# A change to a kernel

A Trainium2 kernel in Tile. Each change is traced through the code before it is run; then its result is given, and at the end why.

## The inputs

From the reference program:

~~~python
D_MODEL = 1024
BATCH = 1
SEQ = 512
DEPTH = 2
A_HEADS = 8
A_HEAD_DIM = 64
IDX_HEADS = 8
IDX_DIM = 64
TOPK_MAX = 256
B_HEADS = 8
Q_RANK = 256
KV_RANK = 128
NOPE_DIM = 64
ROPE_DIM = 32
V_DIM = 64
ROPE_THETA = 10000.0
NUM_BUCKETS = 32
MAX_DISTANCE = 128
D_FF = 2816
CONV_WIDTH = 3
Q_BLOCK = 128
LN_EPS = 1e-5
RMS_EPS = 1e-6
DEEPNORM_ALPHA = (2 * DEPTH) ** 0.25
DEEPNORM_BETA = (8 * DEPTH) ** -0.25
A_WIDTH = A_HEADS * A_HEAD_DIM
B_WIDTH = B_HEADS * V_DIM
SPLIT_SIZES = (A_WIDTH, A_WIDTH, A_WIDTH, IDX_HEADS * IDX_DIM, IDX_DIM, IDX_HEADS,
               Q_RANK, KV_RANK, ROPE_DIM, D_MODEL, D_MODEL)
IN_WIDTH = sum(SPLIT_SIZES)
CHUNK = 64
N_A_LAYERS = DEPTH // 2
N_B_LAYERS = DEPTH - N_A_LAYERS
RET_HEADS = 8
RET_QK_DIM = D_MODEL // RET_HEADS
RET_V_DIM = 2 * RET_QK_DIM
RET_QK_WIDTH = RET_HEADS * RET_QK_DIM
RET_WIDTH = RET_HEADS * RET_V_DIM
RET_IN_WIDTH = 2 * RET_QK_WIDTH + 2 * RET_WIDTH
DIFF_HEADS = 8
DIFF_V_DIM = 2 * DIFF_HEAD_DIM
EPS = 1e-6
def setup_inputs(seed=0):
    out = dict(first_inputs(seed))
    for name, value in second_inputs(seed + 1).items():
        if name != "x":
            out[name + "_2"] = value
    return out
def setup_inputs(seed=0):
    import zlib
    import numpy as np
    out = dict(_drawn_inputs(seed))
    spreads = {}
    factors = {'rel_bias': 8.0,
     'b_ada': 4.835,
     'q_norm_g': 8.0,
     'kv_norm_g': 8.0,
     'conv_b': 8.0,
     'kv_norm_2': 3.154,
     'lam_q2_2': 25.488,
     'lam_k2_2': 200.0,
     'sub_norm_b_2': 119.314,
     'lam_k1_2': 4.104}
    for name, (base, spread) in spreads.items():
        noise = np.random.default_rng([zlib.crc32(name.encode()), seed]).standard_normal(out[name].shape)
        drawn = base * np.exp(spread * noise) if base else spread * noise
        out[name] = jnp.asarray(drawn.astype(out[name].dtype))
    for name, factor in factors.items():
        out[name] = (out[name] * factor).astype(out[name].dtype)
    return out
~~~

## The kernel

This version passes the check below. Parts that the changes do not touch are left out, as marked.

~~~python
import math
from contextlib import ExitStack
import numpy as np
import concourse.bass as bass
import concourse.tile as tile
from concourse import mybir
from concourse._compat import with_exitstack
# ... lines 8 to 13 stand in the diff
S = 512
D = 1024
KD = D // P
NT = S // P
DEPTH = 2
HEADS = 8
D_FF = 2816
NF = D_FF // P
BUCKETS = 32
TOPK = 128
ALPHA = (2 * DEPTH) ** 0.25
# ... lines 25 to 44 left out
def _constants():
# ... lines 46 to 49 left out
    tri = np.zeros((P, S), f)
    tri[:, S - P:] = np.where(r[None, :] <= r[:, None], 0.0, NEG)
    out["tri"] = tri
    blk = np.zeros((P, S), f)
# ... lines 54 to 64 left out
    dec = np.zeros((HEADS, P, S))
    e = np.arange(S)[None, :] - r[:, None]
    for h in range(HEADS):
        dec[h] = np.where(e >= 0, np.exp(np.maximum(e, 0) * gam[h]), 0.0) * (P ** -0.5)
# ... lines 69 to 78 left out
@with_exitstack
def kernel_body(ctx: ExitStack, tc: tile.TileContext, A: dict, out: bass.AP, upto=99, probe=None):
# ... lines 81 to 102 stand in the diff
    vts = nc.vector.tensor_scalar
    vtt = nc.vector.tensor_tensor
    stt = nc.vector.scalar_tensor_tensor
    def f(ap):
        return ap.bitcast(F32)
# ... lines 108 to 113 stand in the diff
        for a, b in ((0, 2), (0, 3), (1, 2)):
            for p in parts:
                nc.tensor.matmul(ps, lhsT=p[a], rhs=p[b], start=start and i == 0, stop=stop and i == n - 1)
                i += 1
    def wload(src, n=1024):
        raw = wp.tile([P, 1024], F32, tag="raw", name=nm("raw"))
        nc.sync.dma_start(raw[:, :n], src)
        hi = wp.tile([P, 1024], F32R, tag="hi", name=nm("hi"))
        lo = wp.tile([P, 1024], F32R, tag="lo", name=nm("lo"))
        split_sb(raw[:, :n], hi[:, :n], lo[:, :n])
        return hi, lo
    def proj_T(hT, w, n=P):
        ps = ps_t()
        mm3(ps[:n], [(w[0][:, k * n:(k + 1) * n], w[1][:, k * n:(k + 1) * n], hT[0][k // 4][:, k % 4, :],
                      hT[1][k // 4][:, k % 4, :]) for k in range(KD)])
        return ps
    def cload(name, src, shape, dt=F32):
# ... lines 131 to 136 left out
    tri = cload("tri", A["tri"], [P, S])
    def V(name):
        o, w = VOFF[name]
        return vec[:, o:o + w]
    ones_f = const.tile([P, P], F32, tag="ones_f", name="ones_f")
    nc.vector.memset(ones_f, 1.0)
    ones = const.tile([P, P], F32R, tag="ones", name="ones")
# ... lines 144 to 146 left out
    def rows(src, n):
        return bass.AP(tensor=src.tensor, offset=src.offset, ap=[[0, P], [1, n]])
    def rsqrt(var, eps, n, mul=1.0):
        v = s_t([P, 4])
        vts(v[:, :n], var, mul, eps, op0=ALU.mult, op1=ALU.add)
        r = s_t([P, 4])
        nc.gpsimd.tensor_tensor(r[:, :n], v[:, :n], mhalf[:, :n], op=ALU.pow)
        return r
# ... lines 155 to 206 stand in the diff
            for a, b, hT in outs:
                hf = m_t([P, 4, P])
                for k in range(4):
                    c = q * 4 + k
                    if b is None:
                        vts(hf[:, k, :], ps[:, k, :], a[:, c:c + 1], None, op0=ALU.mult)
                    else:
                        vts(hf[:, k, :], ps[:, k, :], a[:, c:c + 1], b[:, c:c + 1], op0=ALU.mult, op1=ALU.add)
                split_sb(hf, hT[0][q][:, :, cols], hT[1][q][:, :, cols])
    def new_hT():
        return [b_t(), b_t()], [b_t(), b_t()]
    def position_tables():
# ... lines 219 to 224 left out
        rel = m_t()
# ... lines 226 to 232 left out
        for turn, add in ((0.25, math.pi / 2), (0.0, 0.0)):
# ... lines 234 to 248 left out
    bias_d = dram.tile([HEADS, S, S], F32, name="bias_d")
    def rel_bias(rel):
        rb = V("relb")
        dl = s_t([P, 8])
        vtt(dl, rb[:, 0:8], rb[:, 8:16], op=ALU.subtract)
        vts(dl, dl, 8.0, None, op0=ALU.mult)
        dh, dr = m_t([P, 8], F32R), m_t([P, 8], F32R)
        nc.vector.tensor_copy(dh, dl)
        vtt(dr, dl, f(dh), op=ALU.subtract)
        tabs = [m_t([P, 4, P], F32R) for _ in range(2)]
        zero = m_t([P, 4, P])
        nc.vector.memset(zero, 0.0)
        for t, d in zip(tabs, (dh, dr)):
            nc.vector.tensor_copy(t, zero)
            for g in range(4):
                for q in range(4):
                    c = g * 32 + q * 8
                    nc.vector.tensor_copy(t[q * 32:(q + 1) * 32, g, c:c + 8], f(d)[q * 32:(q + 1) * 32, :])
        thr = m_t([P, P])
        for q in range(4):
            r = slice(q * 32, (q + 1) * 32)
            vts(thr[r], rel[r, q::4], small[r, 0:1], None, op0=ALU.subtract)
        for s in range(S // 16):
# ... lines 272 to 325 stand in the diff
            act(vst[g][:, tt, :, 0, :], src, AF.Copy)
            vtt(vst[g][:, tt, :, 1, :], src, f(vst[g][:, tt, :, 0, :]), op=ALU.subtract)
    def new_vst():
# ... lines 329 to 334 stand in the diff
        for o in (0, 64):
            act(ik[0][o:o + 64], ps[0:64], AF.Copy)
# ... lines 337 to 348 stand in the diff
        vtt(t1[64:80], t1[64:80], t2[64:80], op=ALU.add)
        t3, t4 = m_t(), m_t()
        vtt(t3[96:112], ms[96:112], cosr[96:112], op=ALU.mult)
# ... lines 352 to 360 stand in the diff
                r = m_t()
                act(r, ps, AF.Copy)
                raw.append(r)
            n = len(raw)
# ... lines 365 to 371 stand in the diff
                for tt in range(NT):
                    sq = m_t()
                    act(sq[:, :P], ps[:, tt, :], AF.Square, accum_out=ss[:, i * 4 + tt:i * 4 + tt + 1])
# ... lines 375 to 377 left out
            if n == 2:
                tot = s_t([P, 4])
                vtt(tot, ss[:, 0:4], ss[:, 4:8], op=ALU.add)
            rs = rsqrt(tot, RMS_EPS, 4, mul=1.0 / width)
            res = []
# ... lines 383 to 389 stand in the diff
                nf = m_t([P, NT, P])
                act(nf, ps, AF.Copy, scale=g)
                hi, lo = m_t(dt=F32R), m_t(dt=F32R)
# ... lines 393 to 396 left out
        ckv = norm_T([proj_T(hT, w)], f"kvn{l}", 128)[0]
        psq = []
        for c in (2, 3):
            w = wload(A["w_in"][l, c])
            psq.append(proj_T(hT, w))
        cq = norm_T(psq, f"qn{l}", 256)
# ... lines 403 to 408 stand in the diff
            ps = proj_T(hT, w)
            iq = m_t(dt=F32R), m_t(dt=F32R)
            act(iq[0], ps, AF.Copy)
            vtt(iq[1], ps, f(iq[0]), op=ALU.subtract)
            for h in (2 * j, 2 * j + 1):
                hr = slice((h % 2) * 64, (h % 2) * 64 + 64)
# ... lines 415 to 421 stand in the diff
                    if h == 0:
                        vts(sc[i][:, :n], r[:, :n], iw[:, i, 0:1], None, op0=ALU.mult)
                    else:
                        stt(sc[i][:, :n], r[:, :n], iw[:, i, h:h + 1], sc[i][:, :n], op0=ALU.mult, op1=ALU.add)
        sel = [tri[:, S - P:]]
        for i in range(1, NT):
            n = (i + 1) * P
            vtt(sc[i][:, i * P:n], sc[i][:, i * P:n], tri[:, S - P:], op=ALU.add)
            if probe:
                probe(f"sc{l}_{i}", sc[i][:, :n])
            for _ in range(TOPK // 8):
# ... lines 433 to 450 stand in the diff
            c = slice(j * P, (j + 1) * P)
            mm3(ps, [(wk[0][:, c], wk[1][:, c], ckv[0], ckv[1])])
            ks = []
            for o in range(2):
                k = m_t(dt=F32R), m_t(dt=F32R)
                src = ps[o * 64:o * 64 + 64]
# ... lines 457 to 469 stand in the diff
                vtt(t[64:96], ps[96:128], sinr[64:96], op=ALU.mult)
                vtt(qf[64:96], qf[64:96], t[64:96], op=ALU.add)
                q = m_t(dt=F32R), m_t(dt=F32R)
# ... lines 473 to 485 stand in the diff
                c = slice(tt * P, (tt + 1) * P)
                mm3(pv[tt], [(hT[0][hh // 2][:, (hh % 2) * 2 + k, c], hT[1][hh // 2][:, (hh % 2) * 2 + k, c],
                              w[0][:, k * S:(k + 1) * S], w[1][:, k * S:(k + 1) * S]) for k in range(2)],
                    start=hh == 0, stop=hh == 3)
        for tt in range(NT):
            v_stack(vst, pv[tt], tt)
# ... lines 492 to 499 stand in the diff
                qk.append(t)
            for o in range(2):
                h = 2 * j + o
# ... lines 503 to 554 stand in the diff
            nc.vector.bn_stats(st[:, q, :], t[q])
        mv = s_t([P, 2])
        nc.vector.bn_aggr(mv, st)
        r = rsqrt(mv[:, 1:2], eps, 1)
        for q in range(2):
            vts(t[q], t[q], mv[:, 0:1], r[:, 0:1], op0=ALU.subtract, op1=ALU.mult)
    def gain_shift(z, gB, bB):
        for q in range(2):
            vtt(z[q], z[q], gB[q], op=ALU.mult)
            vtt(z[q], z[q], bB[q], op=ALU.add)
    def affine(l, which, sh, sc):
        g, b = V(f"{which}_g{l}"), V(f"{which}_b{l}")
        a = const.tile([P, KD], F32, tag="aff_a", name=nm("aff_a"), bufs=2)
        c = const.tile([P, KD], F32, tag="aff_b", name=nm("aff_b"), bufs=2)
        stt(a, sc, 1.0, g, op0=ALU.add, op1=ALU.mult)
        stt(c, sc, 1.0, b, op0=ALU.add, op1=ALU.mult)
# ... lines 571 to 577 stand in the diff
                for q in range(2):
                    nc.tensor.matmul(pss[tt][q], lhsT=x[a][:, c], rhs=w[b][:, q * S:(q + 1) * S],
                                     start=k == 0 and n == 0, stop=k == nk - 1 and n == 2)
        for k in range(nk - tail):
            w, x = wload(src(k)), lhs(k)
            for tt in range(NT):
                go_(k, x, w, tt)
        ops = [(k, lhs(k), wload(src(k))) for k in range(nk - tail, nk)]
        for tt in range(NT):
# ... lines 587 to 622 stand in the diff
        probe("sinr", sinr)
    if upto <= 0:
        return
    for l in range(DEPTH):
        merged = mixer(l, hT, (cosr, sinr))
        if probe:
# ... lines 629 to 653 stand in the diff
            for a_ in range(2):
                ps = proj_T(hT, wload(A["w_up"][l, 2 * j + a_]))
                c = 2 * j + a_
                u = m_t()
                act(u, ps, AF.Identity, scale=cw[:, 3 * c + 2:3 * c + 3], bias=cb[:, c:c + 1])
                for d in (1, 2):
                    stt(u[:, d:], ps[:, :S - d], cw[:, 3 * c + 2 - d:3 * c + 3 - d], u[:, d:], op0=ALU.mult,
# ... lines 661 to 685 stand in the diff
        if upto <= 2 + l:
            return
    def rope_split(ps, cos, sin, half):
        t1, t2 = m_t(), m_t()
        vtt(t1, ps, cos, op=ALU.mult)
# ... lines 691 to 693 left out
        vtt(t1, t1, t2, op=ALU.add)
        hi, lo = m_t(dt=F32R), m_t(dt=F32R)
        split_sb(t1, hi, lo)
        return hi, lo
# ... lines 698 to 704 stand in the diff
        sg = [m_t([P, 2, 256]) for _ in range(2)]
        for which in range(2):
            pv = [ps_t([P, 2, 256]) for _ in range(2)]
# ... lines 708 to 714 left out
            for g in range(2):
                if which == 0:
                    act(vh[g][0], pv[g], AF.Copy)
# ... lines 718 to 735 stand in the diff
            o = po[i // 2][:, i % 2, :]
            mm3(o, [(sT[0][:, j, c], sT[1][:, j, c], vh[j // 2][0][:, j % 2, :], vh[j // 2][1][:, j % 2, :])
                    for j in range(i + 1)])
            st = s_t([P, 6])
# ... lines 740 to 746 stand in the diff
                vts(t[:, i % 2, :], po[g][:, i % 2, :], mv[:, i, 0:1], r[:, i:i + 1], op0=ALU.subtract, op1=ALU.mult)
            vtt(t, t, sg[g], op=ALU.mult)
            for i in (2 * g, 2 * g + 1):
# ... lines 750 to 759 stand in the diff
            ss = s_t([P, 2])
            for q in range(2):
                act(m_t(), ps[q], AF.Square, accum_out=ss[:, q:q + 1])
# ... lines 763 to 781 stand in the diff
    blk = const.tile([P, S], F32, tag="tri", name="blk")
    nc.sync.dma_start(blk, A["blk"])
# ... lines 784 to 787 left out
    sm = s_t([P, 2])
    nc.vector.tensor_reduce(sm, pr, axis=mybir.AxisListType.X, op=ALU.add)
    ex = s_t([P, 2])
    act(ex, sm, AF.Exp)
    nlam = const.tile([P, 1], F32, tag="lam", name="nlam")
    stt(nlam, ex[:, 1:2], -LAMBDA_INIT, ex[:, 0:1], op0=ALU.add, op1=ALU.subtract)
    subg = const.tile([P, 1], F32, tag="subg", name="subg")
    vts(subg, V("sub"), 0.5 * (1.0 - LAMBDA_INIT), None, op0=ALU.mult)
    go = [m_t() for _ in range(HEADS)]
    for h in range(HEADS):
# ... lines 798 to 804 stand in the diff
        for g in range(2):
            act(v[g][:, :, 0, :], ps[:, 2 * g:2 * g + 2, :], AF.Copy)
            vtt(v[g][:, :, 1, :], ps[:, 2 * g:2 * g + 2, :], f(v[g][:, :, 0, :]), op=ALU.subtract)
        q = rope_split(proj_T(hq, wload(A["w_b"][h, 2])), cos3[0], cos3[1], 32)
        psg = proj_T(hq, wload(A["w_b"][h, 3]))
# ... lines 810 to 862 stand in the diff
    w = w[:, cols]
    return np.ascontiguousarray(w.reshape(-1, P, w.shape[1]).transpose(1, 0, 2).reshape(P, -1))
def _layout(x):
    a = {}
    o = np.concatenate([[0], np.cumsum(_IN_W)])
    qa, ka, va, iq, ik, iw, cq, ckv, kr, ga, gb = [np.arange(o[i], o[i + 1]) for i in range(11)]
    misc = np.concatenate([ik, kr[:16], iw, iw, kr[16:], kr[16:]])
    tiles = [misc, ckv, cq[:P], cq[P:]] + [iq[j * P:(j + 1) * P] for j in range(4)]
# ... lines 871 to 876 left out
    for l in range(DEPTH):
        w = x["w_in"][l]
        part = [_cols(w, t) for t in tiles]
# ... lines 880 to 884 left out
    for h in range(HEADS):
        n, r1, r2 = np.arange(64), 64 + np.arange(16), 80 + np.arange(16)
        uq.append(h * 96 + np.concatenate([n, r1, r2, r2, r1]))
    uq = np.concatenate(uq)
# ... lines 889 to 900 stand in the diff
        for j in range(NF):
# ... lines 902 to 961 left out
~~~

## The check

Each version is built for the chip and then run in the instruction-level simulator with its race detector on. The run must end, and the outputs must be finite and agree with the reference within bounds. A version can fail by a data race, a semaphore race, a deadlock, NaN or inf, wrong values, a read of memory that it has not written, or a refusal by the build. The simulator fills memory that was never written with NaN and refuses most reads of bytes that still belong to an earlier tile. Tile gives a tile its slot at its first write; tiles of one tag take their slots in the order in which the code first writes them, while other ready work may be reordered; a deadlock over slots is found when the kernel is built.

## Change 1, to the kernel above

~~~diff
--- before.py
+++ after.py
@@ -8,6 +8,7 @@
 F32 = mybir.dt.float32
 F32R = mybir.dt.float32r
 I32 = mybir.dt.int32
+BF16 = mybir.dt.bfloat16
 AF = mybir.ActivationFunctionType
 ALU = mybir.AluOpType
 P = 128
@@ -81,22 +82,35 @@
     nc = tc.nc
     const = ctx.enter_context(tc.tile_pool(name="const", bufs=1))
     wp = ctx.enter_context(tc.tile_pool(name="wp", bufs=3))
-    big = ctx.enter_context(tc.tile_pool(name="big", bufs=10))
-    mid = ctx.enter_context(tc.tile_pool(name="mid", bufs=30))
+    big = ctx.enter_context(tc.tile_pool(name="big", bufs=8))
+    mid = ctx.enter_context(tc.tile_pool(name="mid", bufs=36))
     tiny = ctx.enter_context(tc.tile_pool(name="tiny", bufs=24))
-    psum = ctx.enter_context(tc.tile_pool(name="psum", bufs=8, space=bass.MemoryType.PSUM))
+    psum = ctx.enter_context(tc.tile_pool(name="psum", bufs=2, space=bass.MemoryType.PSUM))
     dram = ctx.enter_context(tc.tile_pool(name="dram", bufs=1, space=bass.MemoryType.DRAM))
     count = [0]
     def nm(s):
         count[0] += 1
         return f"{s}_{count[0]}"
-    def m_t(shape=(P, S), dt=F32, tag="t", bufs=None):
-        kw = {} if bufs is None else {"bufs": bufs}
-        return mid.tile(list(shape), dt, tag=tag, name=nm(tag), **kw)
+    def m_t(shape=(P, S), dt=F32):
+        return mid.tile(list(shape), dt, tag="t", name=nm("t"))
+    def d_t(shape=(P, S), dt=F32):
+        return mid.tile(list(shape), dt, tag="d", name=nm("d"), bufs=8)
+    def from_dram(src, n=S):
+        t = d_t()
+        nc.sync.dma_start(t[:, :n], src)
+        return t
+    def spill(t):
+        d = dram.tile([P, S], F32, name=nm("keep"))
+        nc.sync.dma_start(d, t)
+        return d
     def b_t(shape=(P, 4, S), dt=F32R):
         return big.tile(list(shape), dt, tag="b", name=nm("b"))
-    def ps_t(shape=(P, S)):
-        return psum.tile(list(shape), F32, tag="ps", name=nm("ps"))
+    banks = {"pj": 2, "lg": 3, "tr": 2, "po": 1}
+    def ps_t(shape=(P, S), tag="pj"):
+        return psum.tile(list(shape), F32, tag=tag, name=nm(tag), bufs=banks[tag])
+    def all_banks():
+        t = [ps_t(tag=tag) for tag in ("pj", "lg", "tr", "lg", "tr", "lg", "pj", "po")]
+        return [t[2 * i:2 * i + 2] for i in range(NT)]
     def s_t(shape):
         return tiny.tile(list(shape), F32, tag="s", name=nm("s"))
     act = nc.scalar.activation
@@ -108,6 +122,10 @@
     def split_sb(src, hi, lo):
         act(hi, src, AF.Copy)
         vtt(lo, src, f(hi), op=ALU.subtract)
+    def split_new(src):
+        hi, lo = m_t(dt=F32R), m_t(dt=F32R)
+        split_sb(src, hi, lo)
+        return hi, lo
     def mm3(ps, parts, start=True, stop=True):
         n = 3 * len(parts)
         i = 0
@@ -155,52 +173,52 @@
     silu_c = const.tile([P, KD], F32, tag="silu_c", name="silu_c")
     act(silu_c, V("c"), AF.Silu)
     mod = {}
-    def mod_acc(l, i):
-        hi, lo = [], []
+    def mod_acc(l, i, early=False):
         acc = [m_t(), m_t()]
         for k in range(KD):
-            raw = wp.tile([P, 1024], F32, tag="raw", name=nm("raw"))
-            nc.sync.dma_start(raw, A["w_ada"][l, k * P:(k + 1) * P, i * D:(i + 1) * D])
+            src = A["w_ada"][l, k * P:(k + 1) * P, i * D:(i + 1) * D]
+            if early:
+                raw = wp.tile([P, 1024], F32, tag="raw", name=nm("raw"))
+                nc.sync.dma_start(raw, src)
+                part = [raw[:, q * S:(q + 1) * S] for q in range(2)]
+            else:
+                part = [mid.tile([P, S], F32, tag="ada", name=nm("ada"), bufs=2) for q in range(2)]
+                for q in range(2):
+                    nc.sync.dma_start(part[q], src[:, q * S:(q + 1) * S])
             for q in range(2):
-                s = raw[:, q * S:(q + 1) * S]
                 if k == 0:
-                    vts(acc[q], s, silu_c[:, 0:1], None, op0=ALU.mult)
+                    vts(acc[q], part[q], silu_c[:, 0:1], None, op0=ALU.mult)
                 else:
-                    stt(acc[q], s, silu_c[:, k:k + 1], acc[q], op0=ALU.mult, op1=ALU.add)
-        for q in range(2):
-            h, w = m_t(dt=F32R), m_t(dt=F32R)
-            split_sb(acc[q], h, w)
-            hi.append(h)
-            lo.append(w)
-        return hi, lo
-    def mod_cols(l, i):
-        hi, lo = mod_acc(l, i)
+                    stt(acc[q], part[q], silu_c[:, k:k + 1], acc[q], op0=ALU.mult, op1=ALU.add)
+        return [split_new(t) for t in acc]
+    def mod_cols(l, i, early=False):
+        acc = mod_acc(l, i, early)
         ps = ps_t([P, KD, 2])
         for k in range(KD):
             c = slice((k % 4) * P, (k % 4 + 1) * P)
-            nc.tensor.matmul(ps[:, k, :], lhsT=hi[k // 4][:, c], rhs=ones[:, :2], start=True, stop=False)
-            nc.tensor.matmul(ps[:, k, :], lhsT=lo[k // 4][:, c], rhs=ones[:, :2], start=False, stop=True)
+            for a in range(2):
+                nc.tensor.matmul(ps[:, k, :], lhsT=acc[k // 4][a][:, c], rhs=ones[:, :2], start=a == 0, stop=a == 1)
         r = const.tile([P, KD], F32, tag=f"mod{i}", name=nm("mod"))
         vtt(r, ps[:, :, 0], V(f"b_ada{l}")[:, i * KD:(i + 1) * KD], op=ALU.add)
         return r
-    def mod_rows(l, i, scale):
-        hi, lo = mod_acc(l, i)
-        r = []
+    def mod_row(l, i, scale):
+        acc = mod_acc(l, i)
+        d = dram.tile([1, D], F32, name=nm("row"))
         for q in range(2):
-            brow = m_t()
+            brow = mid.tile([P, S], F32, tag="ada", name=nm("ada"), bufs=2)
             o = i * D + q * S
             nc.sync.dma_start(brow[0:1, :], A["b_ada"][l:l + 1, o:o + S])
             ps = ps_t()
-            nc.tensor.matmul(ps, lhsT=ones_f[0:1, :], rhs=brow[0:1, :], start=True, stop=False)
-            nc.tensor.matmul(ps, lhsT=ones, rhs=hi[q], start=False, stop=False)
-            nc.tensor.matmul(ps, lhsT=ones, rhs=lo[q], start=False, stop=True)
+            for a in range(2):
+                nc.tensor.matmul(ps[0:2], lhsT=ones[:, :2], rhs=acc[q][a], start=a == 0, stop=a == 1)
             g = m_t()
-            act(g, ps, AF.Copy, scale=scale)
-            r.append(g)
-        return r
+            vtt(g[0:1], ps[0:1], brow[0:1], op=ALU.add)
+            vts(g[0:1], g[0:1], scale, None, op0=ALU.mult)
+            nc.sync.dma_start(d[0:1, q * S:(q + 1) * S], g[0:1])
+        return d[0]
     def to_T(z, tt, outs):
         for q in range(2):
-            ps = ps_t([P, 4, P])
+            ps = ps_t([P, 4, P], "tr")
             for k in range(4):
                 nc.tensor.transpose(ps[:, k, :], z[q][:, k * P:(k + 1) * P], ident)
             cols = slice(tt * P, (tt + 1) * P)
@@ -272,54 +290,63 @@
             n = (s // 8 + 1) * P
             ps = ps_t()
             for g in range(4):
-                m = m_t(dt=F32R)
+                m = d_t(dt=F32R)
                 vts(m[:, :n], rel[:, :n], thr[:, s * 4 + g:s * 4 + g + 1], None, op0=ALU.is_le)
                 for i in range(2):
                     nc.tensor.matmul(ps[:, :n], lhsT=tabs[i][:, g, :], rhs=m[:, :n], start=g == 0 and i == 0,
                                      stop=g == 3 and i == 1)
-            o = m_t()
+            o = d_t()
             act(o[:, :n], ps[:, :n], AF.Copy)
             dst = bass.AP(tensor=bias_d.tensor, offset=bias_d.offset + s * 16 * S,
                           ap=[[S, 16], [S * S, HEADS], [1, n]])
             nc.sync.dma_start(dst, o[:, :n])
-    def softmax_rows(ps, mask, n, scale):
-        l = m_t()
+    def softmax_rows(ps, mask, n, scale, l=None):
+        l = m_t() if l is None else l
         mx = s_t([P, 1])
         nc.vector.tensor_tensor_reduce(l[:, :n], ps[:, :n], mask, scale=-scale, scalar=3e38, op0=ALU.add,
                                        op1=ALU.min, accum_out=mx)
-        p = m_t()
         sm = s_t([P, 1])
-        act(p[:, :n], l[:, :n], AF.Exp, bias=mx, scale=-1.0, accum_out=sm)
-        return p, sm
+        act(l[:, :n], l[:, :n], AF.Exp, bias=mx, scale=-1.0, accum_out=sm)
+        return l, sm
     def recip(x):
         r = s_t([P, 1])
         nc.vector.reciprocal(r, x)
         return r
+    def new_pT():
+        return [[[m_t([P, 2, 256], F32R) for _ in range(2)] for _ in range(g + 1)] for g in range(2)]
     def p_to_T(p, i, pT):
-        ps = ps_t([P, 4, P])
+        ps = ps_t([P, 4, P], "tr")
         for j in range(i + 1):
             nc.tensor.transpose(ps[:, j, :], p[:, j * P:(j + 1) * P], ident)
-        dst = [t[:, :i + 1, i * P:(i + 1) * P] for t in pT]
-        act(dst[0], ps[:, :i + 1, :], AF.Copy)
-        vtt(dst[1], ps[:, :i + 1, :], f(dst[0]), op=ALU.subtract)
+        c = slice((i % 2) * P, (i % 2 + 1) * P)
+        for g in range(i // 2 + 1):
+            m = min(2, i + 1 - 2 * g)
+            hi, lo = [t[:, :m, c] for t in pT[i // 2][g]]
+            src = ps[:, 2 * g:2 * g + m, :]
+            act(hi, src, AF.Copy)
+            vtt(lo, src, f(hi), op=ALU.subtract)
     def attention(q, k, vst, h, mask, scale, y):
-        pT = b_t(), b_t()
-        for i in range(NT):
-            n = (i + 1) * P
-            ps = ps_t()
-            c = slice(i * P, n)
-            mm3(ps[:, :n], [(q[0][:, c], q[1][:, c], k[0][:, :n], k[1][:, :n])])
-            p, sm = softmax_rows(ps, mask(i), n, scale)
-            vts(p[:, :n], p[:, :n], recip(sm), None, op0=ALU.mult)
-            p_to_T(p, i, pT)
-        ps = ps_t()
-        for st in range(NT):
-            for a in range(2):
-                nc.tensor.matmul(ps[:, st * P:], lhsT=vst[:, st, h % 4, :, :], rhs=pT[a][:, st, st * P:],
-                                 start=st == 0 and a == 0, stop=st == NT - 1 and a == 1)
+        po = ps_t(tag="po")
+        for g in range(2):
+            pT = [[m_t([P, 2, 256], F32R) for _ in range(2)] for _ in range(g + 1)]
+            for i in (2 * g, 2 * g + 1):
+                n = (i + 1) * P
+                ps = ps_t(tag="lg")
+                c = slice(i * P, n)
+                mm3(ps[:, :n], [(q[0][:, c], q[1][:, c], k[0][:, :n], k[1][:, :n])])
+                m = mask(i)
+                p, sm = softmax_rows(ps, m[0], n, scale, m[1])
+                vts(p[:, :n], p[:, :n], recip(sm), None, op0=ALU.mult)
+                p_to_T(p, i, {i // 2: pT})
+            for st in range(2 * g + 2):
+                o = P if st == 2 * g + 1 else 0
+                for a in range(2):
+                    nc.tensor.matmul(po[:, g * 256 + o:(g + 1) * 256], lhsT=vst[:, st, h % 4, :, :],
+                                     rhs=pT[st // 2][a][:, st % 2, o:], start=st == 0 and a == 0,
+                                     stop=st == 2 * g + 1 and a == 1)
         t = m_t()
-        act(t[0:64], ps[64:128], AF.Copy)
-        vtt(y[(h % 2) * 64:(h % 2) * 64 + 64], ps[0:64], t[0:64], op=ALU.add)
+        act(t[0:64], po[64:128], AF.Copy)
+        vtt(y[(h % 2) * 64:(h % 2) * 64 + 64], po[0:64], t[0:64], op=ALU.add)
     def v_stack(vst, ps, tt):
         for g in range(2):
             src = ps[:, g * 256:(g + 1) * 256].rearrange("p (h d) -> p h d", h=4)
@@ -329,6 +356,8 @@
         return [b_t([P, 4, 4, 2, 64]) for _ in range(2)]
     def mixer(l, hT, tabs):
         cosr, sinr = tabs
+        if probe:
+            probe("@misc", None)
         w = wload(A["w_in"][l, 0])
         ps = proj_T(hT, w)
         ik = m_t(dt=F32R), m_t(dt=F32R)
@@ -337,12 +366,11 @@
             vtt(ik[1][o:o + 64], ps[0:64], f(ik[0][o:o + 64]), op=ALU.subtract)
         ms = m_t()
         act(ms[64:128], ps[64:128], AF.Copy)
-        psw = ps_t([P, NT, 32])
+        psw = ps_t([P, NT, 32], "tr")
         for tt in range(NT):
             nc.tensor.transpose(psw[:, tt, :], ms[64:96, tt * P:(tt + 1) * P], ident[64:96, 64:96])
         iw = const.tile([P, NT, 8], F32, tag="iw", name=nm("iw"))
         vts(iw, psw[:, :, 16:24], HEADS ** -0.5, None, op0=ALU.mult)
-        kr = m_t(dt=F32R), m_t(dt=F32R)
         t1, t2 = m_t(), m_t()
         vtt(t1[64:80], ms[64:80], cosr[64:80], op=ALU.mult)
         vtt(t2[64:80], ps[96:112], sinr[64:80], op=ALU.mult)
@@ -352,9 +380,10 @@
         vtt(t4[96:112], ps[64:80], sinr[96:112], op=ALU.mult)
         vtt(t3[96:112], t3[96:112], t4[96:112], op=ALU.add)
         nc.sync.dma_start(t1[80:96], t3[96:112])
-        split_sb(t1[64:96], kr[0][64:96], kr[1][64:96])
-        if probe:
-            probe(f"kr{l}", f(kr[0][64:96]))
+        kr = cosr[0:32].bitcast(F32R), cosr[32:64].bitcast(F32R)
+        split_sb(t1[64:96], kr[0], kr[1])
+        if probe:
+            probe(f"kr{l}", f(kr[0]))
         def norm_T(psl, gname, width):
             raw = []
             for ps in psl:
@@ -365,7 +394,7 @@
             rT = []
             ss = s_t([P, 4 * n])
             for i, r in enumerate(raw):
-                ps = ps_t([P, NT, P])
+                ps = ps_t([P, NT, P], "tr")
                 for tt in range(NT):
                     nc.tensor.transpose(ps[:, tt, :], r[:, tt * P:(tt + 1) * P], ident)
                 o = m_t([P, NT, P])
@@ -383,7 +412,7 @@
             for i, o in enumerate(rT):
                 for tt in range(NT):
                     vts(o[:, tt, :], o[:, tt, :], rs[:, tt:tt + 1], None, op0=ALU.mult)
-                ps = ps_t([P, NT, P])
+                ps = ps_t([P, NT, P], "tr")
                 for tt in range(NT):
                     nc.tensor.transpose(ps[:, tt, :], o[:, tt, :], ident)
                 g = V(gname)[:, i:i + 1]
@@ -403,6 +432,8 @@
         if probe:
             probe(f"ckv{l}", f(ckv[0]))
             probe(f"cq{l}", f(cq[0][0]))
+        if probe:
+            probe("@idx", None)
         sc = [None] + [m_t() for _ in range(3)]
         for j in range(4):
             w = wload(A["w_in"][l, 4 + j])
@@ -415,7 +446,7 @@
                 for i in range(1, NT):
                     n = (i + 1) * P
                     c = slice(i * P, n)
-                    ps = ps_t()
+                    ps = ps_t(tag="lg")
                     mm3(ps[:, :n], [(iq[0][hr, c], iq[1][hr, c], ik[0][hr, :n], ik[1][hr, :n])])
                     r = m_t()
                     act(r[:, :n], ps[:, :n], AF.Relu, scale=0.125)
@@ -433,18 +464,29 @@
                 m8 = s_t([P, 8])
                 nc.vector.max(m8, sc[i][:, :n])
                 nc.vector.match_replace(sc[i][:, :n], m8, sc[i][:, :n], TAKEN)
-            t = const.tile([P, n], F32, tag=f"sel{i}", name=nm("sel"))
+            t = const.tile([P, n], BF16, tag=f"sel{i}", name=nm("sel"))
             vts(t, sc[i][:, :n], 0.1 * TAKEN, NEG, op0=ALU.is_gt, op1=ALU.mult)
             sel.append(t)
+        if probe:
+            probe("@mla", None)
         yb = [m_t() for _ in range(4)]
-        wk = wload(A["w_ukv"][l])
+        wv = wload(A["w_ukv"][l, 1], S)
         vst = new_vst()
         for tt in range(NT):
             ps = ps_t()
             c = slice(tt * P, (tt + 1) * P)
-            mm3(ps, [(ckv[0][:, c], ckv[1][:, c], wk[0][:, S:], wk[1][:, S:])])
+            mm3(ps, [(ckv[0][:, c], ckv[1][:, c], wv[0][:, :S], wv[1][:, :S])])
             v_stack(vst, ps, tt)
-        wq = [wload(A["w_uq"][l, k]) for k in range(2)]
+        raw = wp.tile([P, 1024], F32, tag="raw", name=nm("raw"))
+        nc.sync.dma_start(raw[:, :S], A["w_ukv"][l, 0])
+        wk = split_new(raw[:, :S])
+        wq = []
+        for a in range(2):
+            raw = wp.tile([P, 1024], F32, tag="raw", name=nm("raw"))
+            nc.sync.dma_start(raw, A["w_uq"][l, a])
+            t = b_t([P, 2, 1024])
+            split_sb(raw, t[:, 0, :], t[:, 1, :])
+            wq.append(t)
         scale_b = 96 ** -0.5
         for j in range(4):
             ps = ps_t()
@@ -457,13 +499,13 @@
                 act(k[0][0:64], src, AF.Copy)
                 vtt(k[1][0:64], src, f(k[0][0:64]), op=ALU.subtract)
                 for a in range(2):
-                    nc.gpsimd.tensor_copy(k[a][64:96], f(kr[a][64:96]))
+                    act(k[a][64:96], f(kr[a]), AF.Copy)
                 ks.append(k)
             for o in range(2):
                 h = 2 * j + o
                 ps = ps_t()
                 c = slice(h * P, (h + 1) * P)
-                mm3(ps, [(wq[a][0][:, c], wq[a][1][:, c], cq[a][0], cq[a][1]) for a in range(2)])
+                mm3(ps, [(wq[a][:, 0, c], wq[a][:, 1, c], cq[a][0], cq[a][1]) for a in range(2)])
                 qf, t = m_t(), m_t()
                 act(qf[0:64], ps[0:64], AF.Copy)
                 vtt(qf[64:96], ps[64:96], cosr[64:96], op=ALU.mult)
@@ -473,13 +515,25 @@
                 split_sb(qf[0:96], q[0][0:96], q[1][0:96])
                 k = ks[o]
                 attention((q[0][0:96], q[1][0:96]), (k[0][0:96], k[1][0:96]), vst[h // 4], h,
-                          lambda i: tri[:, S - (i + 1) * P:], scale_b, yb[j])
+                          lambda i: (tri[:, S - (i + 1) * P:], None), scale_b, yb[j])
         if probe:
             for j in range(4):
                 probe(f"yb{l}_{j}", yb[j])
+            probe("@ga", None)
+        def gate_tanh(j, a):
+            th = m_t()
+            act(th, proj_T(hT, wload(A["w_in"][l, 20 + 2 * j + a])), AF.Tanh, scale=0.5)
+            return th
+        ta = [spill(gate_tanh(j, 0)) for j in range(KD)]
+        if l == 0:
+            if probe:
+                probe("@bias", None)
+            rel_bias(rel)
+        if probe:
+            probe("@dsa", None)
         ya = [m_t() for _ in range(4)]
         vst = new_vst()
-        pv = [ps_t() for _ in range(NT)]
+        pv = [ps_t(tag=t) for t in ("pj", "lg", "pj", "lg")]
         for hh in range(4):
             w = wload(A["w_in"][l, 16 + hh])
             for tt in range(NT):
@@ -492,8 +546,7 @@
         for j in range(4):
             qk = []
             for a in range(2):
-                w = wload(A["w_in"][l, 8 + 2 * j + a])
-                ps = proj_T(hT, w)
+                ps = proj_T(hT, wload(A["w_in"][l, 8 + 2 * j + a]))
                 t = m_t(dt=F32R), m_t(dt=F32R)
                 act(t[0], ps, AF.Copy)
                 vtt(t[1], ps, f(t[0]), op=ALU.subtract)
@@ -503,52 +556,53 @@
                 hr = slice(o * 64, o * 64 + 64)
                 def mask(i):
                     n = (i + 1) * P
-                    b = m_t(tag="bi", bufs=3)
-                    nc.sync.dma_start(b[:, :n], bias_d[h, i * P:n, :n])
+                    b = from_dram(bias_d[h, i * P:n, :n], n)
                     nc.gpsimd.tensor_tensor(b[:, :n], b[:, :n], sel[i], op=ALU.add)
-                    return b[:, :n]
+                    return b[:, :n], b
                 attention((qk[0][0][hr], qk[0][1][hr]), (qk[1][0][hr], qk[1][1][hr]), vst[h // 4], h,
                           mask, 0.125, ya[j])
         if probe:
             for j in range(4):
                 probe(f"ya{l}_{j}", ya[j])
-        ys = []
-        for y in (ya, yb):
+            probe("@gb", None)
+        def branch(a, y):
             hi, lo = b_t(), b_t()
             for j in range(4):
                 split_sb(y[j], hi[:, j, :], lo[:, j, :])
-            ys.append((hi, lo))
+            for jj in range(4):
+                w = wload(A["w_branch"][l, a, jj])
+                for j in range(2):
+                    ps = ps_t(tag="lg")
+                    mm3(ps, [(w[0][:, (j * 4 + k) * P:(j * 4 + k + 1) * P], w[1][:, (j * 4 + k) * P:(j * 4 + k + 1) * P],
+                              hi[:, k, :], lo[:, k, :]) for k in range(4)])
+                    yield 2 * jj + j, ps
+        mb = []
+        for j, ps in branch(1, yb):
+            th = gate_tanh(j, 1)
+            stt(th, th, 1.0, ps, op0=ALU.add, op1=ALU.mult)
+            mb.append(spill(th))
+        if l == 0:
+            mods[0] = mod_row(0, 2, 0.5), mod_cols(0, 3), mod_cols(0, 4)
+        if probe:
+            probe("@gate", None)
         merged = []
-        for j in range(KD):
-            parts = []
-            wb = wload(A["w_branch"][l, j])
-            for a in range(2):
-                w = wload(A["w_in"][l, 20 + 2 * j + a])
-                ps = proj_T(hT, w)
-                th = m_t()
-                act(th, ps, AF.Tanh, scale=0.5)
-                ps = ps_t()
-                mm3(ps, [(wb[0][:, (a * 4 + k) * P:(a * 4 + k + 1) * P], wb[1][:, (a * 4 + k) * P:(a * 4 + k + 1) * P],
-                          ys[a][0][:, k, :], ys[a][1][:, k, :]) for k in range(4)])
-                stt(th, th, 1.0, ps, op0=ALU.add, op1=ALU.mult)
-                parts.append(th)
-            vtt(parts[0], parts[0], parts[1], op=ALU.add)
-            hi, lo = m_t(dt=F32R), m_t(dt=F32R)
-            split_sb(parts[0], hi, lo)
-            merged.append((hi, lo))
+        for j, ps in branch(0, ya):
+            th, m = from_dram(ta[j]), from_dram(mb[j])
+            stt(th, th, 1.0, ps, op0=ALU.add, op1=ALU.mult)
+            vtt(th, th, m, op=ALU.add)
+            merged.append(split_new(th))
         return merged
     def bcast_row(src):
+        return [from_dram(rows(src[q * S:(q + 1) * S], S)) for q in range(2)]
+    def residual(xo, y, gB):
         r = []
         for q in range(2):
+            x = from_dram(xo[q])
             t = m_t()
-            nc.sync.dma_start(t, rows(src[q * S:(q + 1) * S], S))
+            vtt(t, y[q], gB[q], op=ALU.mult)
+            stt(t, x, ALPHA, t, op0=ALU.mult, op1=ALU.add)
             r.append(t)
         return r
-    def residual(xo, y, q, gB):
-        t = m_t()
-        vtt(t, y, gB[q], op=ALU.mult)
-        stt(t, xo[q], ALPHA, t, op0=ALU.mult, op1=ALU.add)
-        return t
     def layer_norm(t, eps=LN_EPS):
         st = s_t([P, 2, 6])
         for q in range(2):
@@ -571,7 +625,7 @@
         vtt(c, c, sh, op=ALU.add)
         return a, c
     def out_proj(lhs, src, nk, consume, tail=3):
-        pss = [[ps_t(), ps_t()] for _ in range(NT)]
+        pss = all_banks()
         def go_(k, x, w, tt):
             c = slice(tt * P, (tt + 1) * P)
             for n, (a, b) in enumerate(((0, 0), (0, 1), (1, 0))):
@@ -587,36 +641,27 @@
             for k, x, w in ops:
                 go_(k, x, w, tt)
             consume(tt, pss[tt])
-    def split_new(src):
-        hi, lo = m_t(dt=F32R), m_t(dt=F32R)
-        split_sb(src, hi, lo)
-        return hi, lo
-    def rms_z(x):
+    def rms_scale(z, x):
         ss = s_t([P, 2])
-        z = [m_t(), m_t()]
         for q in range(2):
-            act(z[q], x[q], AF.Square, accum_out=ss[:, q:q + 1])
+            act(m_t(), x[q], AF.Square, accum_out=ss[:, q:q + 1])
         tot = s_t([P, 1])
         vtt(tot, ss[:, 0:1], ss[:, 1:2], op=ALU.add)
         r = rsqrt(tot, RMS_EPS, 1, mul=1.0 / D)
         for q in range(2):
             vts(z[q], x[q], r[:, 0:1], None, op0=ALU.mult)
-        return z
-    xr = []
-    for tt in range(NT):
-        h = [m_t(), m_t()]
-        for q in range(2):
-            nc.scalar.dma_start(h[q], A["x"][tt * P:(tt + 1) * P, q * S:(q + 1) * S])
-        xr.append(h)
-    sc1 = mod_cols(0, 1)
-    sh1 = mod_cols(0, 0)
+    xr = [[A["x"][tt * P:(tt + 1) * P, q * S:(q + 1) * S] for q in range(2)] for tt in range(NT)]
+    if probe:
+        probe("@mod0", None)
+    sc1 = mod_cols(0, 1, True)
+    sh1 = mod_cols(0, 0, True)
     a0 = const.tile([P, KD], F32, tag="a0", name="a0")
     vts(a0, sc1, 1.0, None, op0=ALU.add)
     hT = new_hT()
     for tt in range(NT):
-        to_T(xr[tt], tt, [(a0, sh1, hT)])
+        to_T([from_dram(t) for t in xr[tt]], tt, [(a0, sh1, hT)])
     rel, cosr, sinr = position_tables()
-    rel_bias(rel)
+    mods = {}
     if probe:
         probe("hT", f(hT[0][0][:, 0, :]))
         probe("cosr", cosr)
@@ -629,25 +674,24 @@
             probe(f"merged{l}", f(merged[0][0]))
         if upto <= 1:
             return
-        g1B = mod_rows(l, 2, 0.5)
-        sh2, sc2 = mod_cols(l, 3), mod_cols(l, 4)
+        if probe:
+            probe("@wout", None)
+        g1, sh2, sc2 = mods[l]
         a, b = affine(l, "ln1", sh2, sc2)
-        gB, bB = bcast_row(A["ln_rows"][l, 0]), bcast_row(A["ln_rows"][l, 1])
-        new = [[None, None] for _ in range(NT)]
+        gT, gB, bB = bcast_row(g1), bcast_row(A["ln_rows"][l, 0]), bcast_row(A["ln_rows"][l, 1])
+        new = [None] * NT
         hT = new_hT()
         def mixed(tt, ps):
-            new[tt] = [residual(xr[tt], ps[q], q, g1B) for q in range(2)]
-            layer_norm(new[tt])
-            to_T(new[tt], tt, [(a, b, hT)])
-            gain_shift(new[tt], gB, bB)
+            z = residual(xr[tt], ps, gT)
+            layer_norm(z)
+            to_T(z, tt, [(a, b, hT)])
+            gain_shift(z, gB, bB)
+            new[tt] = [spill(t) for t in z]
         out_proj(lambda k: merged[k], lambda k: A["w_out"][l, k * P:(k + 1) * P], KD, mixed)
         xr = new
         if probe:
             probe(f"x1_{l}", xr[0][0])
-        if l + 1 < DEPTH:
-            sh1, sc1 = mod_cols(l + 1, 0), mod_cols(l + 1, 1)
-        g2B = mod_rows(l, 5, 1.0)
-        aT = [b_t(dt=F32) for _ in range((NF + 3) // 4)]
+        aT = [t[:, k, :] for t in [b_t(dt=F32) for _ in range(4)] for k in range(4)] + [m_t() for _ in range(NF - 16)]
         cw, cb = V(f"cw{l}"), V(f"cb{l}")
         for j in range(NF):
             uu = []
@@ -661,25 +705,32 @@
                         op1=ALU.add)
                 uu.append(u)
             act(uu[0], uu[0], AF.Silu)
-            vtt(aT[j // 4][:, j % 4, :], uu[0], uu[1], op=ALU.mult)
-        if probe:
-            probe(f"aT{l}", aT[0][:, 0, :])
+            vtt(aT[j], uu[0], uu[1], op=ALU.mult)
+        if probe:
+            probe(f"aT{l}", aT[0])
+        g2 = mod_row(l, 5, 1.0)
+        if l + 1 < DEPTH:
+            sh1, sc1 = mod_cols(l + 1, 0), mod_cols(l + 1, 1)
+            mods[l + 1] = mod_row(l + 1, 2, 0.5), mod_cols(l + 1, 3), mod_cols(l + 1, 4)
+        if probe:
+            probe("@down", None)
         last = l + 1 == DEPTH
         if not last:
             a, b = affine(l, "ln2", sh1, sc1)
-        gB, bB = bcast_row(A["ln_rows"][l, 2]), bcast_row(A["ln_rows"][l, 3])
-        new = [[None, None] for _ in range(NT)]
+        gT, gB, bB = bcast_row(g2), bcast_row(A["ln_rows"][l, 2]), bcast_row(A["ln_rows"][l, 3])
+        new = [None] * NT
         hT = new_hT()
         def fed(tt, ps):
-            new[tt] = [residual(xr[tt], ps[q], q, g2B) for q in range(2)]
-            layer_norm(new[tt])
+            z = residual(xr[tt], ps, gT)
+            layer_norm(z)
             if not last:
-                to_T(new[tt], tt, [(a, b, hT)])
-                gain_shift(new[tt], gB, bB)
-            else:
-                gain_shift(new[tt], gB, bB)
-                to_T(rms_z(new[tt]), tt, [(V("pre0"), None, hT)])
-        out_proj(lambda k: split_new(aT[k // 4][:, k % 4, :]), lambda k: A["w_down"][l, k * P:(k + 1) * P], NF, fed)
+                to_T(z, tt, [(a, b, hT)])
+            gain_shift(z, gB, bB)
+            new[tt] = [spill(t) for t in z]
+            if last:
+                rms_scale(z, z)
+                to_T(z, tt, [(V("pre0"), None, hT)])
+        out_proj(lambda k: split_new(aT[k]), lambda k: A["w_down"][l, k * P:(k + 1) * P], NF, fed)
         xr = new
         if probe:
             probe(f"x2_{l}", xr[0][0])
@@ -698,7 +749,9 @@
     cos2 = [const.tile([P, S], F32, tag=f"rope{i}", name=nm("rope2")) for i in range(2)]
     for i in range(2):
         nc.sync.dma_start(cos2[i], A["rope2"][i])
-    goT = [b_t(dt=F32) for _ in range(4)]
+    if probe:
+        probe("@ret", None)
+    goT = []
     for h in range(HEADS):
         qk = [rope_split(proj_T(hT, wload(A["w_in_a"][h, a])), cos2[0], cos2[1], 64) for a in range(2)]
         vh = [(m_t([P, 2, 256], F32R), m_t([P, 2, 256], F32R)) for _ in range(2)]
@@ -718,18 +771,17 @@
                     vtt(vh[g][1], pv[g], f(vh[g][0]), op=ALU.subtract)
                 else:
                     act(sg[g], pv[g], AF.Silu)
-        dec = m_t(tag="bi", bufs=3)
-        nc.sync.dma_start(dec, A["decay"][h])
+        dec = from_dram(A["decay"][h])
         sT = b_t(), b_t()
         for j in range(NT):
             n = S - j * P
-            ps = ps_t()
+            ps = ps_t(tag="lg")
             c = slice(j * P, (j + 1) * P)
             mm3(ps[:, :n], [(qk[1][0][:, c], qk[1][1][:, c], qk[0][0][:, j * P:], qk[0][1][:, j * P:])])
             t = m_t()
             vtt(t[:, :n], ps[:, :n], dec[:, :n], op=ALU.mult)
             split_sb(t[:, :n], sT[0][:, j, j * P:], sT[1][:, j, j * P:])
-        po = [ps_t([P, 2, 256]) for _ in range(2)]
+        po = [ps_t([P, 2, 256], t) for t in ("po", "lg")]
         mv = s_t([P, NT, 2])
         for i in range(NT):
             c = slice(i * P, (i + 1) * P)
@@ -740,7 +792,7 @@
             nc.vector.bn_stats(st, o)
             nc.vector.bn_aggr(mv[:, i, :], st)
         r = rsqrt(mv[:, :, 1], RMS_EPS, 4)
-        pst = [ps_t(), ps_t()]
+        pst = [ps_t(tag="tr"), ps_t(tag="tr")]
         for g in range(2):
             t = m_t([P, 2, 256])
             for i in (2 * g, 2 * g + 1):
@@ -750,10 +802,11 @@
                 for e in range(2):
                     nc.tensor.transpose(pst[e][:, i * P:(i + 1) * P], t[:, i % 2, e * P:(e + 1) * P], ident)
         for e in range(2):
-            k = 2 * h + e
-            act(goT[k // 4][:, k % 4, :], pst[e], AF.Copy)
+            t = m_t()
+            act(t, pst[e], AF.Copy)
+            goT.append(spill(t))
     if probe:
-        probe("go0", goT[0][:, 0, :])
+        probe("go0", goT[0])
     def normed_out(lhs, src, nk, post, done):
         pB = bcast_row(post)
         def consume(tt, ps):
@@ -763,19 +816,32 @@
             tot = s_t([P, 1])
             vtt(tot, ss[:, 0:1], ss[:, 1:2], op=ALU.add)
             r = rsqrt(tot, RMS_EPS, 1, mul=1.0 / D)
+            z = []
             for q in range(2):
-                t = m_t()
+                t, x = m_t(), from_dram(xr[tt][q])
                 stt(t, ps[q], r[:, 0:1], pB[q], op0=ALU.mult, op1=ALU.mult)
-                vtt(xr[tt][q], xr[tt][q], t, op=ALU.add)
-            done(tt)
+                vtt(t, t, x, op=ALU.add)
+                z.append(t)
+            done(tt, z)
         out_proj(lhs, src, nk, consume)
+    if probe:
+        probe("@outa", None)
     hk, hq = new_hT(), new_hT()
-    normed_out(lambda k: split_new(goT[k // 4][:, k % 4, :]), lambda k: A["w_out_a"][k * P:(k + 1) * P], 16,
-               A["post"][0], lambda tt: to_T(rms_z(xr[tt]), tt, [(V("kvnorm"), None, hk), (V("pre1"), None, hq)]))
+    new = [None] * NT
+    def between(tt, z):
+        new[tt] = [spill(t) for t in z]
+        y = [m_t(), m_t()]
+        rms_scale(y, z)
+        to_T(y, tt, [(V("kvnorm"), None, hk), (V("pre1"), None, hq)])
+    normed_out(lambda k: split_new(from_dram(goT[k])), lambda k: A["w_out_a"][k * P:(k + 1) * P], 16,
+               A["post"][0], between)
+    xr = new
     if probe:
         probe("x3", xr[0][0])
     if upto <= 4:
         return
+    if probe:
+        probe("@diff", None)
     cos3 = [const.tile([P, S], F32, tag=f"rope{i}", name=nm("rope3")) for i in range(2)]
     for i in range(2):
         nc.sync.dma_start(cos3[i], A["rope2"][2 + i])
@@ -798,7 +864,7 @@
         k = rope_split(proj_T(hk, wload(A["w_b"][h, 0])), cos3[0], cos3[1], 32)
         vT = m_t()
         act(vT, proj_T(hk, wload(A["w_b"][h, 1])), AF.Copy)
-        ps = ps_t([P, NT, P])
+        ps = ps_t([P, NT, P], "tr")
         for tt in range(NT):
             nc.tensor.transpose(ps[:, tt, :], vT[:, tt * P:(tt + 1) * P], ident)
         v = [m_t([P, 2, 2, P], F32R) for _ in range(2)]
@@ -810,53 +876,53 @@
         gt = m_t()
         act(gt, psg, AF.Tanh, scale=0.5)
         stt(gt, gt, 1.0, psg, op0=ALU.add, op1=ALU.mult)
-        pT = b_t(), b_t()
         r0 = s_t([P, NT])
-        for i in range(NT):
-            n = (i + 1) * P
-            c = slice(i * P, n)
-            pp = []
-            for a in range(2):
-                hr = slice(a * 64, a * 64 + 64)
-                ps = ps_t()
-                mm3(ps[:, :n], [(q[0][hr, c], q[1][hr, c], k[0][hr, :n], k[1][hr, :n])])
-                pp.append(softmax_rows(ps, blk[:, S - n:], n, 0.125))
-            (p0, s0), (p1, s1) = pp
-            nc.vector.reciprocal(r0[:, i:i + 1], s0)
-            cf = s_t([P, 1])
-            stt(cf, recip(s1), nlam, s0, op0=ALU.mult, op1=ALU.mult)
-            stt(p0[:, :n], p1[:, :n], cf, p0[:, :n], op0=ALU.mult, op1=ALU.add)
-            p_to_T(p0, i, pT)
         o = m_t([P, NT, P])
         ss = s_t([P, NT])
         for g in range(2):
-            ps = ps_t([P, 2, 2, P])
+            pT = [[m_t([P, 2, 256], F32R) for _ in range(2)] for _ in range(g + 1)]
             for i in (2 * g, 2 * g + 1):
-                c = slice(i * P, (i + 1) * P)
+                n = (i + 1) * P
+                c = slice(i * P, n)
+                pp = []
+                for a in range(2):
+                    hr = slice(a * 64, a * 64 + 64)
+                    ps = ps_t(tag="lg")
+                    mm3(ps[:, :n], [(q[0][hr, c], q[1][hr, c], k[0][hr, :n], k[1][hr, :n])])
+                    pp.append(softmax_rows(ps, blk[:, S - n:], n, 0.125))
+                (p0, s0), (p1, s1) = pp
+                nc.vector.reciprocal(r0[:, i:i + 1], s0)
+                cf = s_t([P, 1])
+                stt(cf, recip(s1), nlam, s0, op0=ALU.mult, op1=ALU.mult)
+                stt(p0[:, :n], p1[:, :n], cf, p0[:, :n], op0=ALU.mult, op1=ALU.add)
+                p_to_T(p0, i, {i // 2: pT})
+            ps = ps_t([P, 2, 2, P], "po")
+            for i in (2 * g, 2 * g + 1):
                 for j in range(i + 1):
                     for a in range(2):
-                        nc.tensor.matmul(ps[:, i % 2], lhsT=pT[a][:, j, c], rhs=v[j // 2][:, j % 2],
-                                         start=j == 0 and a == 0, stop=j == i and a == 1)
+                        nc.tensor.matmul(ps[:, i % 2], lhsT=pT[j // 2][a][:, j % 2, (i % 2) * P:(i % 2 + 1) * P],
+                                         rhs=v[j // 2][:, j % 2], start=j == 0 and a == 0, stop=j == i and a == 1)
             t = m_t([P, 2, P])
             act(t, ps[:, :, 1, :], AF.Copy)
             vtt(o[:, 2 * g:2 * g + 2, :], ps[:, :, 0, :], t, op=ALU.add)
-        t = m_t([P, NT, P])
-        for i in range(NT):
-            act(t[:, i, :], o[:, i, :], AF.Square, accum_out=ss[:, i:i + 1])
+            for i in (2 * g, 2 * g + 1):
+                act(t[:, i % 2, :], o[:, i, :], AF.Square, accum_out=ss[:, i:i + 1])
         vtt(ss, ss, r0, op=ALU.mult)
         vtt(ss, ss, r0, op=ALU.mult)
         r = rsqrt(ss, RMS_EPS, NT, mul=1.0 / P)
         vtt(r, r, r0, op=ALU.mult)
-        ps = ps_t([P, NT, P])
+        ps = ps_t([P, NT, P], "tr")
         for i in range(NT):
             vts(o[:, i, :], o[:, i, :], r[:, i:i + 1], None, op0=ALU.mult)
             nc.tensor.transpose(ps[:, i, :], o[:, i, :], ident)
         stt(go[h], ps.rearrange("p a b -> p (a b)"), subg, gt, op0=ALU.mult, op1=ALU.mult)
     if probe:
         probe("gob0", go[0])
-    def store(tt):
+    def store(tt, z):
         for q in range(2):
-            nc.sync.dma_start(out[tt * P:(tt + 1) * P, q * S:(q + 1) * S], xr[tt][q])
+            nc.sync.dma_start(out[tt * P:(tt + 1) * P, q * S:(q + 1) * S], z[q])
+    if probe:
+        probe("@outb", None)
     normed_out(lambda k: split_new(go[k]), lambda k: A["w_out_b"][k * P:(k + 1) * P], HEADS, A["post"][1], store)
 _IN_W = [512, 512, 512, 512, 64, 8, 256, 128, 32, D, D]
 def _cols(w, cols):
@@ -889,12 +955,10 @@
     a["w_uq"] = np.stack([w[:, uq].reshape(2, P, D) for w in x["w_uq"]])
     kv = np.concatenate([h * 128 + np.arange(64) for h in range(HEADS)] +
                         [h * 128 + 64 + np.arange(64) for h in range(HEADS)])
-    a["w_ukv"] = x["w_ukv"][:, :, kv]
-    br = []
-    for l in range(DEPTH):
-        br.append(np.stack([np.concatenate([_cols(x[n][l], np.arange(j * P, (j + 1) * P))
-                                            for n in ("w_branch_a", "w_branch_b")], axis=1) for j in range(KD)]))
-    a["w_branch"] = np.stack(br)
+    a["w_ukv"] = x["w_ukv"][:, :, kv].reshape(DEPTH, P, 2, S).transpose(0, 2, 1, 3)
+    a["w_branch"] = np.stack([np.stack([np.stack([
+        np.concatenate([_cols(x[n][l], np.arange(j * P, (j + 1) * P)) for j in (2 * jj, 2 * jj + 1)], axis=1)
+        for jj in range(4)]) for n in ("w_branch_a", "w_branch_b")]) for l in range(DEPTH)])
     up = []
     for l in range(DEPTH):
         t = []
~~~

### Trace

1. Hunks in order.
 - BF16 name added.
 - Pools: `big` 10→8, `mid` "t" 30→36, new tag "d" (8), "bi" gone. PSUM is split into tags pj 2, lg 3, tr 2, po 1. `from_dram`, `spill` and `all_banks` are new.
 - `split_new` moves up.
 - Unless `early` is set, `mod_acc` streams through "ada" (2 slots). `mod_rows` becomes `mod_row`, which writes one DRAM row. `to_T` takes "tr" banks.
 - `rel_bias` uses "d". `softmax_rows` works in place. `p_to_T` and `attention` use [P,2,256] tiles and a "po" bank.
 - Mixer: `psw` on "tr"; `kr` moves into unused rows of `cosr`; `norm_T` on "tr"; scores on "lg"; `sel` in BF16; `wk`/`wv`/`wq` loaded apart; the gates of branch a are spilled; `rel_bias` moves to layer 0's mixer; `branch` is a generator.
 - `residual` reads x from DRAM. `out_proj` takes `all_banks()`.
 - `rms_scale`, the layer loop, retention, `normed_out` and `store` follow the spill scheme; the differential block takes "lg", "tr" and "po" banks and [P,2,256] tiles.
 - Host layout: `w_ukv` and `w_branch` reshaped.

2. Space. `mid` goes from 33 to 46 slots of 2 KiB (66 to 92 KiB), `big` from 80 to 64 KiB, and `sel` shrinks from 4608 to 2304 bytes. Net growth is under 8 KiB. The `const` sum needs left-out lines (the width of `vec`, the rope tables), so no total can be formed. PSUM is 2+3+2+1 = 8 banks of 2 KiB, exactly the memory.

3. Host layouts. `w_ukv` [DEPTH,128,1024] reshaped to (DEPTH,P,2,S) and transposed gives [l,0] = the k columns and [l,1] = the v columns. The kernel reads `A["w_ukv"][l, 1]` for v and `[l, 0]` for k: consistent. `w_branch[l,a,jj]` concatenates two blocks of 512 columns, and the read is `(j * 4 + k) * P` for j in 0..1, k in 0..3: consistent.

4. `attention`. For g=0, i=0: `p_to_T` writes `t[:, :1, 0:128]`. For i=1 it writes `[:, :2, 128:256]`. So slot st=1, columns 0..127, stays unwritten. Does the product read it? `o = P if st == 2 * g + 1 else 0` starts st=1 at column 128: unread. For g=1, pT[0] takes two j blocks from both i, pT[1] takes m=1 for i=2 and m=2 for i=3; st=3 starts at 128. No unwritten read. The matmul with `start` is st=0, a=0 over all 256 columns of the group. The second group's `start` clears bits in the same bank after group 0 has finished, and data is kept: harmless.

5. `softmax_rows` in place: `act(l, l, Exp)` reads and writes the same elements, and the mask tile b serves as both mask and output elementwise. Values are unchanged.

6. `mod_row`: a matmul with M=2 into `ps[0:2]`, then `vtt(g[0:1], ps[0:1], brow[0:1])`, with one PSUM and one SBUF operand. Both halves of d are written before `bcast_row(g1)` reads them through tracked DRAM. Legal, and `brow` row 0 is DMA-written first.

7. `kr`. `split_sb(t1[64:96], kr[0], kr[1])` runs `vtt(lo, src, f(hi))` with src at partition 64 and hi at `cosr[0:32]`, partition 0. Both are SBUF inputs of one tensor_tensor. Before, `kr[0][64:96]` started at 64, like t1. Is that legal? The Trainium skill's VectorE page says that the compiler back end compares the start partitions of a tensor_tensor's SBUF inputs and refuses the instruction when they differ. By that page this line is a fault if the build reaches that back end. The other printed vtt lines with mixed starts, such as `ps[96:112]` with `sinr[64:80]`, have one input in PSUM and are not of this kind. The rows themselves are free: printed reads of `cosr` are at 64:96 and 96:112.

8. `big`: hT 4, vst 2 and wq 2 make 8 in the MLA part. Then vst 2 and the branch hi/lo 2 with hT make 8 again. In the FFN aT takes 4 and hT 4, and the new hT follows the old one's last read. These fit. "d" in `mixed`: gT, gB, bB hold 6, `residual` takes 2 more, 8 in all: fits.

9. `out_proj` banks. `all_banks` gives, in order, pj, lg | tr, lg | tr, lg | pj, po. So `pss[0]` = pj, lg; `pss[1]` = tr, lg; `pss[2]` = tr, lg; `pss[3]` = pj, po. With nk=8 and tail=3, the loop over k=0..4 writes all four tt before any consume. All eight slots are then held, both tr slots by tt=1 and tt=2.

10. `consume(0)` is `mixed`: `residual` reads pj and lg, which frees those two. Then `to_T(z, 0, ...)` asks `ps_t([P, 4, P], "tr")`. This is the third tr tile; it needs the slot of `pss[1][0]` or `pss[2][0]`. The freed pj and lg slots are of other tags and cannot serve.

11. Can tt=1 run ahead to free its tr bank? Its remaining matmuls `go_(k, x, w, 1)` are ready work and may move up. The tile ends with `residual(xo, ps, gT)`, whose `vtt(t, y[q], gB[q])` first writes `t = m_t()`, tag "t". In code order `hf = m_t([P, 4, P])` of `to_T` for tt=0, also tag "t", comes before it. Tiles of one tag are first written in code order, so t of tt=1 cannot be written before hf of tt=0.

12. The first write of hf is `vts(hf[:, k, :], ps[:, k, :], ...)`, which needs the transposes into the third tr tile. Those need the tr slot released by tt=1's or tt=2's `residual`, which comes after hf in tag "t". The cycle is: hf → tr slot → residual(1) → hf. Free "t" slots do not help, since the order and not the count blocks. The old code had one "ps" tag of 8, so tt=0's two freed banks served `to_T`'s two tiles; that closed it there, not here.

13. The same cycle stands in `fed` and in `between`, whose `to_T` follows at tt=0. The final `store` calls no `to_T`.

14. Ranking. The cycle of step 12 holds on every schedule and is found while Tile places slots, when the kernel is built. By the VectorE page, the mixed start partitions of step 7 are refused by the back end, which works on the finished instructions, hence after scheduling. Neither is a timing matter. The forecast is a deadlock over the tr banks, with a build refusal as the second possibility.

Verdict before the run: it deadlocks (chance of passing: 7 in 100).

### Result

The version deadlocked.

~~~text
DeadlockException: Deadlock detected!
Tile blk_20186 (needed by I-20187, InstDMACopy from kernel.py::849) is waiting for a slot of tag 'tri' of pool 'const' (bufs=1); all of that tag's slots are held by tri_81.
Tile rope2_3633_15870 (needed by I-15872, InstDMACopy from kernel.py::751) is waiting for a slot of tag 'rope0' of pool 'const' (bufs=1); all of that tag's slots are held by rope0_352.
Tile rope2_3634_15871 (needed by I-15873, InstDMACopy from kernel.py::751) is waiting for a slot of tag 'rope1' of pool 'const' (bufs=1); all of that tag's slots are held by rope1_364.
Tile ada_1705_7305 (needed by I-7307, InstDMACopy from kernel.py::187) is waiting for a slot of tag 'ada' of pool 'mid' (bufs=2); all of that tag's slots are held by ada_1703_7299, ada_1704_7300.
Tile d_1443_5579 (needed by I-5580, InstDMACopy from kernel.py::100) is waiting for a slot of tag 'd' of pool 'mid' (bufs=8); all of that tag's slots are held by d_1373_5227, d_1374_5229, d_1375_5231, d_1376_5233, d_1377_5235, d_1378_5237, d_1429_5508, d_1431_5513.
Tile tr_1423_5458 (needed by I-5459, InstMatmult from kernel.py::223) is waiting for a slot of tag 'tr' of pool 'psum' (bufs=2); all of that tag's slots are held by tr_1385_5245, tr_1387_5247.
Tile hi_1497_5822 (needed by I-5824, InstActivation from kernel.py::123) is waiting for a slot of tag 'hi' of pool 'wp' (bufs=3); all of that tag's slots are held by hi_1482_5715, hi_1487_5750, hi_1492_5787.
Tile raw_1511_5929 (needed by I-5930, InstDMACopy from kernel.py::138) is waiting for a slot of tag 'raw' of pool 'wp' (bufs=3); all of that tag's slots are held by raw_1496_5820, raw_1501_5857, raw_1506_5892.
If the tiles on a line above must be live at the same time, raise bufs= for their tag or give some of them another tag.
  line 1022, in kernel: with _tile.TileContext(nc) as tc:
~~~

## Trying a fix

Step 12 found it: tr_1423 is the first "tr" tile of `to_T` for tt=0, tr_1385 and tr_1387 are `pss[1][0]` and `pss[2][0]`, and d_1443 is `residual`'s for tt=2. `pss[0]` must supply the "tr" slots. Step 7's mixed starts are mended too.

~~~diff
--- before.py
+++ after.py
@@ -110,5 +110,5 @@
         return psum.tile(list(shape), F32, tag=tag, name=nm(tag), bufs=banks[tag])
     def all_banks():
-        t = [ps_t(tag=tag) for tag in ("pj", "lg", "tr", "lg", "tr", "lg", "pj", "po")]
+        t = [ps_t(tag=tag) for tag in ("tr", "tr", "pj", "lg", "pj", "lg", "lg", "po")]
         return [t[2 * i:2 * i + 2] for i in range(NT)]
     def s_t(shape):
@@ -382,5 +382,6 @@
         nc.sync.dma_start(t1[80:96], t3[96:112])
         kr = cosr[0:32].bitcast(F32R), cosr[32:64].bitcast(F32R)
-        split_sb(t1[64:96], kr[0], kr[1])
+        act(t2[0:32], t1[64:96], AF.Copy)
+        split_sb(t2[0:32], kr[0], kr[1])
         if probe:
             probe(f"kr{l}", f(kr[0]))
~~~

Both "tr" slots come free once tt=0's `residual` has read its banks, before `hf` needs them, in `mixed`, `fed` and `between` alike. The tag counts stay 2, 3, 2 and 1. The copy into `t2[0:32]` keeps the values and starts both inputs at partition 0, with no new slot. The remaining risk is a hidden deadlock in the later phases over "t" or "b", or a fault in left-out lines; the printed counts fit, so a pass is likelier. Chance of passing: 77 in 100.

The patched version passed the check.

The run confirms that the build no longer deadlocks; it was not run on a chip. The patch cures the fault for the check and keeps the split PSUM tags. The `t2[0:32]` hunk was never tested alone: unproven, and it adds a copy that waits until both halves of `t1[64:96]` are written. "`residual` has read its banks" fails for `between`, where `stt(t, ps[q], ...)` reads last. `"tr", "lg"` for tt=0 might also serve, since the second tile of `to_T` can take the slot of the first once its `hf` is written; this was not run. So "`pss[0]` must supply the "tr" slots" asks for more than one slot without need.

## Why change 1 failed

Same-tag first writes follow code order, a settled rule of the check. A tile that waits for a bank therefore also holds back every later tile of the tag that its own reader writes, and free slots of that tag do not help. At least one bank that tt=0 frees must carry the tag that its `to_T` takes, unless a later holder can free one without writing such a tile first.

On a chip. The build stops while the instructions are being ordered, so no program exists and nothing reaches a chip.

The trace in hindsight. Steps 9 to 12 decided it; their bank order, and the five loop trips k=0..4 before the tail, recount correctly.

Step 14 drops the condition of step 7, "if the build reaches that back end". The failing build stopped before it could show a refusal, and the patched version has both inputs of that `vtt` at partition 0. The runs therefore neither confirm nor refute the second forecast for this check.

Step 13's further cycles in `fed` and `between` are not run in the failing version; both use `all_banks`, and the patched version passes through them. Step 7's "free" rows of `cosr` lean on left-out lines; the patched version still writes them and raised nothing there. Step 8's eight "d" tiles match the message.

To carry over. When one PSUM tag is split into several, check for each consumer in turn that its next tile can get a slot: either a bank already free or freed by that consumer carries the tag, or a later holder can free one without first writing a tile of the tag that the waiting tile's own reader writes.
